# A change to a kernel

A Trainium2 kernel in Tile. Each change is traced through the code before it is run; then its result is given, and at the end why.

## The inputs

From the reference program:

~~~python
D_MODEL = 1024
BATCH = 1
SEQ = 256
DEPTH = 1
PLE_DIM = 256
HEAD_DIM = 64
D_MIX = D_MODEL
SB_HEADS = D_MIX // 2 // HEAD_DIM
RET_HEADS = D_MIX // 2 // HEAD_DIM
SB_WIDTH = SB_HEADS * HEAD_DIM
RET_WIDTH = RET_HEADS * HEAD_DIM
D_IN = 3 * SB_WIDTH + 4 * RET_WIDTH
Q_BLOCK = 128
RET_CHUNK = 128
ROPE_BASE = 10000.0
N_EXPERTS = 32
TOP_K = 4
D_EXPERT = D_MODEL
SWIGLU_LIMIT = 7.0
SWIGLU_ALPHA = 1.702
MOE_BLOCK = 128
EPS = 1e-6
GRID_W = 64
N_Q_HEADS = 8
N_KV_HEADS = 2
Q_PER_KV = N_Q_HEADS // N_KV_HEADS
ATTN_WIDTH = N_Q_HEADS * HEAD_DIM
KV_WIDTH = N_KV_HEADS * HEAD_DIM
ROPE_THETA = 10000.0
AXIAL_DIM = HEAD_DIM // 2
SSD_D_INNER = D_MODEL
SSD_HEADDIM = 64
SSD_HEADS = SSD_D_INNER // SSD_HEADDIM
SSD_GROUPS = 2
SSD_HEADS_PER_GROUP = SSD_HEADS // SSD_GROUPS
SSD_STATE = 128
CONV_K = 5
CHUNK = 128
CONV_CH = SSD_D_INNER + 2 * SSD_GROUPS * SSD_STATE
N_BRANCH = 2
D_FF = ((8 * D_MODEL // 3 + 255) // 256) * 256
D_IN_PROJ = sum(IN_SPLITS)
def setup_inputs(seed=0):
    out = dict(first_inputs(seed))
    for name, value in second_inputs(seed + 1).items():
        if name != "x":
            out[name + "_2"] = value
    return out
def setup_inputs(seed=0):
    import zlib
    import numpy as np
    out = dict(_drawn_inputs(seed))
    spreads = {}
    factors = {'sb_q_gain': 2.984,
     'b_up_gate': 4.549,
     'b_down': 5.169,
     'g_ple_norm': 8.0,
     'q_norm_2': 8.0,
     'k_norm_2': 8.0,
     'conv_b_2': 2.752}
    for name, (base, spread) in spreads.items():
        noise = np.random.default_rng([zlib.crc32(name.encode()), seed]).standard_normal(out[name].shape)
        drawn = base * np.exp(spread * noise) if base else spread * noise
        out[name] = __import__('jax').numpy.asarray(drawn.astype(out[name].dtype))
    for name, factor in factors.items():
        out[name] = (out[name] * factor).astype(out[name].dtype)
    return out
~~~

## The kernel

This version passes the check below. Parts that the changes do not touch are left out, as marked.

~~~python
import math
from contextlib import ExitStack
import numpy as np
import concourse.bass as bass
import concourse.tile as tile
from concourse import mybir
from concourse.masks import make_identity
F32 = mybir.dt.float32
F32R = mybir.dt.float32r
I32 = mybir.dt.int32
AF = mybir.ActivationFunctionType
ALU = mybir.AluOpType
AX = mybir.AxisListType
PSUM = bass.MemoryType.PSUM
P = 128
D = 1024
T = 256
EPS = 1e-6
NEG = -1e30
SLOTS = 64
CAP = 64
G = 4
STEPS1 = dict(qa=5.5, ka=11.36, decays=11, qb=17.5, columns=20, kb=20.15, stick=(12, 0.1), ret=(22.27, 1.1),
              gturn=(27, 0.95), gate=(27, 0.1))
STEPS2 = dict(rows=1.15, constants=1, rope=2, chain1=4.08, chain2=7.06, chain3=11.52, conv2=(6.1, 0.55), conv0=(10, 1.01), conv1=(14.0, 0.7),
              bt=12, cb=10.91, xs0=(15.01, 0), states0=17.5, xs1=(18.61, 0.57), k=(18, 0), kturn=21, q=(22.11, 0), qturn=(22.78, 0.65),
              decay=(16.69, 1.2), values=(20.5, 1), states1=29.3, attn=(23.87, 1.42), sigmoid0=(38, 0), gate=(35.49, 1.73),
# ... lines 28 to 31 left out
CW, CB, GMIX, GFFN, GPLE, G1PRE, G2PRE, GSSD, GNG, GNB = 0, 60, 72, 80, 88, 96, 104, 112, 120, 124
# ... lines 33 to 38 left out
def run(gen):
    for _ in gen:
        pass
def weave(steps, pieces, per=1):
    pieces = list(pieces)
    i = 0
    for gen in steps:
        for _ in gen:
            for _ in range(per):
                if pieces and pieces[0][0] <= i:
                    pieces.pop(0)[1]()
            i += 1
    for _, f in pieces:
# ... lines 52 to 62 left out
class Net:
    def __init__(self, tc, a, out, ctx):
        self.tc, self.nc, self.a, self.out, self.ctx = tc, tc.nc, a, out, ctx
        e = ctx.enter_context
        self.cp = e(tc.tile_pool(name="const", bufs=1))
# ... lines 68 to 75 left out
        self.sm = e(tc.tile_pool(name="small", bufs=2))
    def pool(self, es, name, bufs=1, **kw):
        return es.enter_context(self.tc.tile_pool(name=name, bufs=bufs, reuse_waits="tile", **kw))
# ... lines 79 to 90 left out
    def slot(self, w, n, pieces=1):
# ... lines 92 to 97 left out
        else:
            t = self.turn().rearrange("p i c f -> p (i c f)") if o[0] is self.ring else o[0].tile([P, 4096], F32, name="raw", tag=o[1])
            if pieces == 1:
# ... lines 101 to 105 left out
        for i, t in enumerate(ts):
# ... lines 107 to 118 left out
    def split(self, raw, c, n=512, kc=2):
        hi = self.wsp.tile([P, 2, 512], F32R, name="whi")
        lo = self.wsp.tile([P, 2, 512], F32R, name="wlo")
        self.hilo(hi[:, :kc, :n], lo[:, :kc, :n], raw[:, c:c + kc, :n])
        return hi, lo
# ... lines 124 to 127 left out
    def ahead_of(self, es, parts, feat, rms):
        raws = [self.chunk([w[half(i)] for w in parts]) for i in range(2)]
        units = [self.split(raws[0], 0)]
        def between(n):
            if n < 2:
                units.append(self.split(raws[n], 2 - 2 * n))
            else:
                self.r = rms()
        feat(between)
# ... lines 137 to 139 left out
    def lin(self, xh, xl, w, pool, ps, k0=0, nk=None, tag="lin", done=None, pre=(), last=None):
        nc = self.nc
        K, n = w.shape
        kn = K // P
        nk = nk or kn
        if not ps:
            ps.extend(pool.tile([P, 512], F32, name=f"ps_{tag}", tag=tag) for _ in range(2))
        units = []
        for c0 in range(0, kn, 4):
            kc = min(4, kn - c0)
            raw = pre[0][c0 // 4] if pre and c0 // 4 < len(pre[0]) else self.chunk([w[c0 * P:(c0 + kc) * P]])
            for c1 in range(0, kc, 2):
                units.append((k0 + c0 + c1, *(pre[1].pop(0) if pre and pre[1] else self.split(raw, c1, n))))
# ... lines 153 to 155 left out
                with ExitStack() as es:
                    for b in range(2):
                        xs = blk(b)
                        for k1, hi, lo in units:
                            for c in range(2):
                                k = k1 + c
                                nc.tensor.matmul(ps[b][:, :n], xh[:, k, xs], hi[:, c, :n], start=k == 0, stop=False)
                                nc.tensor.matmul(ps[b][:, :n], xh[:, k, xs], lo[:, c, :n], start=False, stop=False)
                                i = nc.tensor.matmul(ps[b][:, :n], xl[:, k, xs], hi[:, c, :n], start=False, stop=k == nk - 1)
# ... lines 165 to 172 left out
    def lin_t(self, xh, xl, parts, pool, tag="lin", done=None, pre=()):
        nc = self.nc
        nk = parts[0].shape[0] // P
        ps = [pool.tile([P, 2, T], F32, name=f"pt_{tag}", tag=tag) for _ in range(2)]
        for c0 in range(0, nk, 4):
            raw = pre[0][c0 // 4] if pre and c0 // 4 < len(pre[0]) else self.chunk([w[c0 * P:c0 * P + 512] for w in parts])
            for c1 in (0, 2):
                hi, lo = pre[1].pop(0) if pre and pre[1] else self.split(raw, c1)
                for c in range(2):
                    k = c0 + c1 + c
                    for j in range(4):
                        o = ps[j // 2][:, j % 2, :]
                        cs = blk(j)
                        nc.tensor.matmul(o, hi[:, c, cs], xh[:, k, :], start=k == 0 and j % 2 == 0, stop=False, skip_group_check=True)
                        nc.tensor.matmul(o, hi[:, c, cs], xl[:, k, :], start=False, stop=False, skip_group_check=True)
                        nc.tensor.matmul(o, lo[:, c, cs], xh[:, k, :], start=False, stop=k == nk - 1, skip_group_check=True)
# ... lines 189 to 191 left out
    def feat(self, x, gcol, hi, lo, pool, tag="m", between=None):
        for n in range(2):
            self.feat_half(x, gcol, hi, lo, pool, n, tag, between)
    def feat_half(self, x, gcol, hi, lo, pool, n, tag="m", between=None):
        nc = self.nc
        pools = pool if type(pool) is tuple else ((pool, tag),) * 2
        ps = [p.tile([P, 4, P], F32, name=f"tr_{t}", tag=t) for p, t in pools]
        for b in range(2):
            for c in range(4):
                nc.tensor.transpose(ps[b][:, c, :], x[:, b, blk(4 * n + c)], self.ident)
        with ExitStack() as es:
            if n == 1 and between:
                for ins in self.last:
                    es.enter_context(self.tc.issue_after(ins))
            for c in range(4):
                k = 4 * n + c
                g = self.gc[:, gcol + k:gcol + k + 1]
                for b in range(2):
                    i = nc.scalar.activation(hi[:, k, blk(b)], ps[b][:, c], AF.Copy, scale=g)
                    j = nc.vector.scalar_tensor_tensor(lo[:, k, blk(b)], ps[b][:, c], g, f32(hi[:, k, blk(b)]), ALU.mult, ALU.subtract)
                if c == PINC:
                    pin = i.ins, j.ins
                if between and (n, c) in BT:
                    with self.tc.issue_after(j.ins):
                        between(BT.index((n, c)))
        self.last, self.pin = (i.ins, j.ins), pin
# ... lines 218 to 237 left out
    def gain_row(self, ap, pool):
        nc = self.nc
        row = pool.tile([1, D], F32, name="growrow")
        nc.scalar.dma_start(row, ap)
        g = pool.tile([P, D], F32, name="growall")
        nc.gpsimd.partition_broadcast(g, row, channels=P)
# ... lines 244 to 255 left out
    def start(self):
        nc, cp, a = self.nc, self.cp, self.a
        nc.scalar.preload_act_table_set("natural_log_exp_and_others")
        self.xt = cp.tile([P, 2, D], F32, name="xt")
# ... lines 260 to 262 left out
        for n in range(2):
            for b in range(2):
                nc.sync.dma_start(self.xt[:, b, half(n)], a["x"][0][blk(b), half(n)])
# ... lines 266 to 269 left out
        self.raw1 = self.chunk([w[512:1024, 0:512]])
# ... lines 271 to 282 left out
    def columns(self, g8, pool, tag):
        ps = pool.tile([P, 8], F32, name="pvec8", tag=tag)
        self.nc.tensor.transpose(ps, g8, self.ident[:8, :8])
        self.nc.vector.tensor_copy(self.gc[:, GMIX:GMIX + 8], ps)
    def small_loads(self, pool):
# ... lines 288 to 309 left out
        for t, n in ((self.dtb, "dt_bias"), (self.alog, "a_log")):
            for i, d in enumerate("fb"):
                ap = a[f"{n}_{d}_2"]
                q.dma_start(t[:, i * 16:i * 16 + 16], bass.AP(tensor=ap.tensor, offset=ap.offset, ap=[[0, P], [1, 16]]))
        self.dskip = self.rows("d_skip_2", 16)
    def dma_start(self, out, in_):
        self.later.append(lambda: self.nc.sync.dma_start(out, in_))
    def more_columns(self, pool, tag):
        ps = pool.tile([P, P], F32, name="pvec", tag=tag)
        self.nc.tensor.transpose(ps, self.vec, self.ident)
        self.nc.vector.tensor_copy(self.gc[:, 0:GMIX], ps[:, 0:GMIX])
        self.nc.vector.tensor_copy(self.gc[:, GMIX + 8:], ps[:, GMIX + 8:])
        g = self.gc[:, GFFN:GFFN + 8].unsqueeze(2).to_broadcast([P, 8, 32])
        self.nc.gpsimd.tensor_tensor(self.wr, self.wr, g, op=ALU.mult)
    def trig(self, pool):
# ... lines 325 to 328 left out
        nc.gpsimd.iota(pi, pattern=[[0, 1]], base=0, channel_multiplier=1)
# ... lines 330 to 335 left out
        row = pool.tile([P, 2], F32, name="row")
        for b in range(2):
            nc.vector.tensor_scalar(row[:, b:b + 1], ge, 2.0 * b, None, ALU.add)
# ... lines 339 to 341 left out
        for i, v in enumerate(list(f1) + list(f2)):
            nc.gpsimd.memset(inv[:, i:i + 1], float(v))
        ang = pool.tile([P, 2, 64], F32, name="ang")
        for b in range(2):
            nc.vector.tensor_scalar(ang[:, b, 0:32], inv[:, 0:32], pos[:, b:b + 1], None, ALU.mult)
            nc.vector.tensor_scalar(ang[:, b, 32:48], inv[:, 32:48], row[:, b:b + 1], None, ALU.mult)
# ... lines 348 to 361 left out
        self.cos = cp.tile([P, 2, 64], F32, name="cos")
        nc.scalar.activation(self.sin, ang, AF.Sin)
        ca = pool.tile([P, 2, 64], F32, name="ca")
        nc.vector.scalar_tensor_tensor(ca, ang, -1.0, ang, ALU.mult, ALU.min)
        nc.vector.tensor_scalar(ca, ca, math.pi / 2, None, ALU.add)
        nc.scalar.activation(self.cos, ca, AF.Sin)
    def mixer(self, g8):
        nc, a, tc, xt = self.nc, self.a, self.tc, self.xt
        with ExitStack() as es:
# ... lines 371 to 384 stand in the diff
            for f in self.later[:6]:
                f()
            self.later = self.later[6:]
            r1 = self.rms(xt, p1.tile([P, 2], F32, name="r1"))
            w = a["w_in"][0]
            mh = p1.tile([P, 8, T], F32R, name="mixh")
            ml = p1.tile([P, 8, T], F32R, name="mixl")
            rope, K = {}, {}
            dv = self.big.tile([P, 2, 8, T], F32, name="dv", tag="g4")
# ... lines 394 to 411 left out
            def masks():
# ... lines 413 to 415 left out
                ntri = p1.tile([P, P], F32, name="ntri")
                nc.gpsimd.memset(ntri, -1.0)
                nc.gpsimd.affine_select(ntri, ntri, pattern=[[-1, P]], compare_op=ALU.is_ge, fill=0.0, base=0, channel_multiplier=1)
                nones = p1.tile([P, P], F32, name="nones")
                nc.gpsimd.memset(nones, -1.0)
# ... lines 421 to 424 left out
                K.update(bones=bones, ntri=ntri, nones=nones)
            def decays():
                dif_i = p2.tile([P, T], I32, name="dif_i", tag="gy2")
                nc.gpsimd.iota(dif_i, pattern=[[1, T]], base=0, channel_multiplier=-1)
                dif = p2.tile([P, T], F32, name="dif", tag="gy", bufs=4)
                nc.gpsimd.tensor_copy(dif, dif_i)
                nc.gpsimd.affine_select(dif, dif, pattern=[[1, T]], compare_op=ALU.is_ge, fill=-NEG, base=0, channel_multiplier=-1)
                dec = dv[:, 0]
                lg = np.log(np.float32(1.0) - np.float32(2.0) ** (np.float32(-5.0) - np.arange(8, dtype=np.float32)))
                for h in range(8):
                    nc.scalar.activation(dec[:, h, :], dif, AF.Exp, scale=float(lg[h]))
                K["dec"] = dec
            def group(col, done, **kw):
                return self.lin(xh, xl, w[:, half(col)], pl, [], done=done, **kw)
            def heads(rope_n, name, gc=None):
                q_ = []
                o = "qk".index(name[0]) * 4
                qT = turned["ab".index(name[1])][:, o:o + 4]
                def done(ps):
                    for b in range(2):
                        q = p2.tile([P, 8, 64], F32, name="hq", bufs=4)
                        nc.scalar.activation(q.rearrange("p h d -> p (h d)"), ps[b], AF.Copy, scale=r1[:, b:b + 1])
                        sq = p2.tile([P, 8, 64], F32, name="hsq")
                        nc.scalar.activation(sq.rearrange("p h d -> p (h d)"), ps[b], AF.Square, scale=r1[:, b:b + 1])
# ... lines 449 to 452 left out
                        if rope_n:
                            rc, rs = rope[rope_n]
                            sw = p2.tile([P, 8, 64], F32, name="hsq")
                            for hf in range(2):
                                s = slice(hf * 32, hf * 32 + 32)
                                o = slice((1 - hf) * 32, (1 - hf) * 32 + 32)
                                nc.vector.tensor_tensor(sw[:, :, s], q[:, :, o], rs[:, b, s].unsqueeze(1).to_broadcast([P, 8, 32]), op=ALU.mult)
                            nc.vector.tensor_tensor(q, q, rc[:, b, :].unsqueeze(1).to_broadcast([P, 8, 64]), op=ALU.mult)
                            nc.vector.tensor_tensor(q, q, sw, op=ALU.add)
# ... lines 462 to 468 stand in the diff
                            nc.scalar.activation(qT[:, :, blk(b)], pt, AF.Copy, scale=gc())
                        else:
                            nc.scalar.copy(qT[:, :, blk(b)], pt)
                return qT, done, turn
            vs = dv[:, 1].rearrange("p c t -> p (c t)").rearrange("p (i b f) -> p i b f", i=2, b=2)
            def plain(i, centre=False):
                v = vs[:, i]
                def done(ps):
                    for b in range(2):
                        nc.scalar.activation(v[:, b, :], ps[b], AF.Copy, scale=r1[:, b:b + 1])
                        if centre:
                            h = v[:, b, :].rearrange("p (h d) -> p h d", d=64)
                            m = self.sm.tile([P, 8], F32, name="hss")
                            nc.vector.tensor_reduce(m, h, AX.X, ALU.add)
# ... lines 483 to 500 stand in the diff
            qb, qb_done, qb_turn = heads("ret_q", "qb")
            kb, kb_done, kb_turn = heads("ret_k", "kb")
            vb, vb_done = plain(1, True)
            rg = p1.tile([P, 2, 512], F32, name="rg")
            def rg_done(ps):
                for b in range(2):
                    g = p2.tile([P, 512], F32, name="hq", bufs=4)
                    nc.scalar.activation(g, ps[b], AF.Copy, scale=r1[:, b:b + 1])
                    e = p2.tile([P, 512], F32, name="hsq")
                    nc.scalar.activation(e, g, AF.Abs)
                    nc.scalar.activation(e, e, AF.Exp, scale=-1.0)
                    nc.scalar.activation(e, e, AF.Ln, bias=1.0)
                    nc.vector.scalar_tensor_tensor(e, g, 0.0, e, ALU.min, ALU.subtract)
                    nc.scalar.activation(e, e, AF.Exp)
# ... lines 515 to 544 stand in the diff
                self.hilo(mh[:, c, :], ml[:, c, :], py)
            def stick(i):
                for f, c in ((stick1, i), (stick2, i - 1), (stick3, i - 2)):
                    if 0 <= c < 4:
# ... lines 549 to 564 stand in the diff
                y2 = p2.tile([P, T], F32, name="gy2")
                nc.scalar.activation(y2, py, AF.Square)
                pv = py_.tile([P, T], F32, name="pv", tag="y")
                nc.tensor.matmul(pv, K["bones"], y2, start=True, stop=True)
                nc.scalar.activation(y2, pv, AF.Ln, bias=self.epsc)
                nc.scalar.activation(y2, y2, AF.Exp, scale=-0.5)
                R["y2", c] = y2
            def ret4(c):
                y = p2.tile([P, T], F32, name="gy", bufs=4)
                nc.vector.tensor_tensor(y, R["py", c], R["y2", c], op=ALU.mult)
                nc.vector.tensor_scalar(y, y, self.gc[:, GNG + c:GNG + c + 1], self.gc[:, GNB + c:GNB + c + 1], ALU.mult, ALU.add)
                R["y", c] = y
            def gate_turn(i):
                pg = pl.tile([P, 2, T], F32, name="pg", tag="lin")
                for c in range(2):
                    for b in range(2):
                        nc.tensor.transpose(pg[:, c, blk(b)], rg[:, b, blk(2 * i + c)], self.ident)
                g = p2.tile([P, 2, T], F32, name="hq", bufs=4)
                nc.scalar.copy(g, pg)
                R["g", i] = g
            def ret5(c):
                y = R["y", c]
                nc.vector.tensor_tensor(y, y, R["g", c // 2][:, c % 2], op=ALU.mult)
                self.hilo(mh[:, 4 + c, :], ml[:, 4 + c, :], y)
            def ret(i):
                for k, f in enumerate((ret1, ret2, ret3, ret4)):
                    if 0 <= i - k < 4:
                        f(i - k)
            po = [[], []]
            def wout(hf, done=None):
                for n in range(2):
                    yield from self.lin(mh, ml, a["w_out"][0][half(hf), half(n)], pl, po[n], k0=4 * hf, nk=8,
                                        done=(lambda ps, n=n: done(n, ps)) if done else None)
            def add(n, ps):
# ... lines 599 to 605 stand in the diff
                      (t["columns"], lambda: self.more_columns(py_, "y")), (t["kb"], kb_turn)]
            pieces += [(row("stick", i), lambda i=i: stick(i)) for i in range(6)]
            pieces += [(row("ret", i), lambda i=i: ret(i)) for i in range(7)]
            pieces += [(row("gturn", i), lambda i=i: gate_turn(i)) for i in range(2)]
            pieces += [(max(row("ret", c + 4), row("gate", c)), lambda c=c: ret5(c)) for c in range(4)]
            pieces.sort(key=lambda p: p[0])
            weave([group(0, qa_done, pre=pre), group(1, ka_done, pre=(self.raws, [])), group(2, va_done), group(3, qb_done), group(4, kb_done),
                   group(5, vb_done), group(6, rg_done), wout(0)], pieces, per=20)
            with ExitStack() as e1:
                for i, _ in enumerate(wout(1, add)):
                    if i == 1:
                        e1.enter_context(tc.issue_after(self.mm))
    def moe(self, stop=None):
        nc, a, tc, xt = self.nc, self.a, self.tc, self.xt
        NG = 32 // G
        with ExitStack() as es:
            b1 = self.pool(es, "moe1")
            hn = b1.tile([P, 2, D], F32, name="hn")
# ... lines 624 to 629 left out
            p_up = self.pool(es, "psup", 2, space=PSUM)
            p_h = self.pool(es, "psh", 2, space=PSUM)
            p_y = self.pool(es, "psy", 2, space=PSUM)
            p_m = self.pool(es, "psm", 2, space=PSUM)
# ... lines 634 to 639 left out
            S, SG, XST, CG, Y, H, U = {}, {}, {}, {}, {}, {}, {}
            extra = []
            flat = lambda t: t.rearrange("p e s -> p (e s)")
            def select(g):
                es_ = slice(g * G, g * G + G)
                S[g] = [b1.tile([P, G, SLOTS], F32, name=f"S{b}") for b in range(2)]
                SG[g] = [b1.tile([P, G, SLOTS], F32, name=f"SG{b}") for b in range(2)]
                XST[g] = (self.big if g % 2 else b1).tile([P, 8, G, SLOTS], F32, name="xst", tag="g3" if g % 2 else "xst")
                for b in range(2):
                    nc.vector.tensor_tensor(S[g][b], iota.unsqueeze(1).to_broadcast([P, G, SLOTS]),
                                            posm[:, b, es_].unsqueeze(2).to_broadcast([P, G, SLOTS]), op=ALU.is_equal)
            def select_gates(g):
                es_ = slice(g * G, g * G + G)
                for b in range(2):
                    nc.gpsimd.tensor_tensor(SG[g][b], S[g][b],
                                            gates[:, b, es_].unsqueeze(2).to_broadcast([P, G, SLOTS]), op=ALU.mult)
            def gather(g, k2):
                ps = p_m.tile([P, 2, G, SLOTS], F32, name="pg", tag="m")
                for kk in range(2):
                    for b in range(2):
                        nc.tensor.matmul(flat(ps[:, kk]), hn[:, b, blk(2 * k2 + kk)], flat(S[g][b]), start=b == 0 and kk == 0, stop=b == 1, skip_group_check=True)
# ... lines 661 to 666 left out
            def gather1(k):
                o = p_m.tile([P, G, SLOTS], F32, name="pg1", tag="m")
                for b in range(2):
                    nc.tensor.matmul(flat(o), hn[:, b, blk(k)], flat(S[0][b]), start=b == 0, stop=b == 1)
                turn_out(0, k, o, k % 2)
            def turn_out(g, k, o, on):
# ... lines 673 to 675 left out
                else:
                    nc.scalar.activation(x, o, AF.Copy, scale=gain)
# ... lines 678 to 685 left out
            def normed(n):
                o = lambda b: hn[:, b, half(n)].rearrange("t (j c p) -> t j c p", j=2, c=2)
                i = lambda b: xt[:, b, half(n)].rearrange("t (j p c) -> t j c p", j=2, c=2)
                nc.scalar.activation(o(0), i(0), AF.Copy, scale=r[:, 0:1])
                nc.gpsimd.tensor_scalar(o(1), i(1), r[:, 1:2], 0.0, ALU.mult, ALU.add)
            def up(ex, ahead=None):
                xst, i = XST[ex // G], ex % G
                ps = [p_up.tile([P, 512], F32, name="pu") for _ in range(2)]
                for k in range(8):
# ... lines 695 to 699 left out
                    for j in range(2):
                        for q in range(2):
                            nc.tensor.matmul(ps[j][q * 64:q * 64 + 64], xst[:, k, i], raw[:, half(2 * q + j)], start=k == 0, stop=k == 7, skip_group_check=True)
# ... lines 703 to 708 left out
            def act(ex):
                u = U.pop(ex)
                hT = b1.tile([P, 8, SLOTS], F32, name="hT31", tag="xst") if ex == 31 else b2.tile([P, 8, SLOTS], F32, name="hT")
                for j in range(2):
# ... lines 713 to 721 left out
                    nc.scalar.activation(sg, gl, AF.Sigmoid, scale=1.702)
# ... lines 723 to 726 left out
            def down(ex):
                hT = H.pop(ex)
                py = p_y.tile([P, 512], F32, name="py", tag="y")
                for k in range(8):
                    if k % 4 == 0:
                        raw = self.slot(a["w_down"][0, ex][k * P:k * P + 512], 4, 2 if ex == 31 and k else 1)
                    for n in range(2):
                        i = nc.tensor.matmul(py[n * 64:n * 64 + 64], hT[:, k], raw[k % 4][:, half(n)], start=k == 0, stop=k == 7, skip_group_check=True)
# ... lines 735 to 739 left out
                nc.scalar.copy(y[:, 0], py[0:64])
                nc.vector.tensor_copy(y[:, 1], py[64:128])
            def combine(c, last=False):
                for n in range(2):
                    for b in range(2):
# ... lines 745 to 747 left out
                        s = xt[:, b, half(n)]
                        nc.vector.tensor_tensor(s, s, po, op=ALU.add)
            with tc.manual_schedule(engines={mybir.EngineType.PE, mybir.EngineType.SP}):
# ... lines 751 to 761 left out
                for ex in range(1, 32):
                    g, i = ex // G, ex % G
                    if ex == 20:
                        self.retire = lambda: extra.append(self.ple_proj(p_m, gates))
# ... lines 766 to 798 left out
    def ple_proj(self, p_m, gates):
        nc, a, xt = self.nc, self.a, self.xt
# ... lines 801 to 810 left out
        def steps():
# ... lines 812 to 830 left out
            for n in range(2):
                for b in range(2):
                    po = p_m.tile([P, 512], F32, name="pbd", tag="m")
                    nc.tensor.matmul(po, gT[:, blk(b)], bd[:, half(n)], start=True, stop=True)
                    s = xt[:, b, half(n)]
# ... lines 836 to 838 left out
    def more_tokens(self, flag, posm, gates, hn, b1, ring3, p_up, p_m):
        nc, a, tc, xt = self.nc, self.a, self.tc, self.xt
        more = nc.values_load(flag[0:1, 0:1], min_val=0, max_val=1)
        with tc.If(more > 0, label="more"):
# ... lines 843 to 855 left out
            with tc.For_i(0, 32, 1) as ev:
# ... lines 857 to 862 left out
                for f in range(8):
                    v = []
                    for i in range(2):
                        wt = ring3.tile([P, 8, P], F32, name="wtf", tag="r0")
                        for c in range(2):
                            nc.sync.dma_start(wt[:, c::2], wu[:, :, c, blk(8 * i + f)])
                        ps = p_up.tile([P, T], F32, name="pf", tag="pu")
                        for k in range(8):
                            nc.tensor.matmul(ps, wt[:, k], xT[:, k], start=k == 0, stop=k == 7)
                        t = b1.tile([P, T], F32, name="hf", tag=("S1", "SG1")[i])
                        nc.vector.tensor_scalar(t, ps, bc[:, 8 * i + f:8 * i + f + 1], 7.0, ALU.add, ALU.min)
                        v.append(t)
                    nc.scalar.activation(ha[:, f], v[0], AF.Sigmoid, scale=1.702)
# ... lines 876 to 878 left out
                for n in range(2):
                    pb = [p_m.tile([P, 512], F32, name="pfd", tag="m") for _ in range(2)]
                    for k in range(8):
                        if k % 2 == 0:
                            wt = ring3.tile([P, 2, 512], F32, name="wdf", tag="r0")
                            nc.sync.dma_start(wt, wd[:, k:k + 2, half(n)])
                        for b in range(2):
                            nc.tensor.matmul(pb[b], ha[:, k, blk(b)], wt[:, k % 2], start=k == 0, stop=k == 7)
                    for b in range(2):
                        nc.vector.scalar_tensor_tensor(xt[:, b, half(n)], pb[b], gc[:, b:b + 1], xt[:, b, half(n)], ALU.mult, ALU.add)
    def turn_half(self, n, pool, tag):
        if n == 0:
            self.rT = self.big.tile([P, 8, T], F32, name="rT", tag="g3")
            self.ss = self.sm.tile([P, 2, 2], F32, name="ss4")
        for b in range(2):
            self.turn_quarter(n, b, pool, tag)
    def turn_quarter(self, n, b, pool, tag, both=False):
        nc, xt = self.nc, self.xt
        nc.scalar.activation(self.junk, xt[:, b, half(n)], AF.Square, accum_out=self.ss[:, b, n:n + 1])
        ps = pool.tile([P, 4, P], F32, name="ptr", tag=tag)
        for c in range(4):
            nc.tensor.transpose(ps[:, c, :], xt[:, b, blk(4 * n + c)], self.ident)
# ... lines 901 to 904 left out
    def route(self, b1, b2, p_h, p_y, p_m, gates, posm, iota, bT, flag):
        nc, a, tc, xt = self.nc, self.a, self.tc, self.xt
        with ExitStack() as es:
            pl = self.pool(es, "route")
# ... lines 909 to 911 left out
            nc.gpsimd.iota(io_i, pattern=[[1, SLOTS]], base=1, channel_multiplier=0)
# ... lines 913 to 916 left out
            nc.gpsimd.affine_select(ustr, self.ones, pattern=[[1, P]], compare_op=ALU.is_gt, fill=0.0, base=0, channel_multiplier=-1)
# ... lines 918 to 923 left out
            if self.rT is None:
                self.turn_half(0, p_y, "y")
# ... lines 926 to 928 left out
            def logits(n, b):
                for j in range(4):
                    k = 4 * n + j
                    nc.tensor.matmul(p4[j * 32:j * 32 + 32, blk(b)], self.wr[:, k], rT[:, k, blk(b)], start=n == 0 and b == 0, stop=n == 1, skip_group_check=True)
# ... lines 933 to 944 left out
            for b in range(2):
                nc.tensor.matmul(pr[:, b], l4[:, blk(b)], id4, start=b == 0, stop=True, skip_group_check=True)
            ex = gt
            m8 = pl.tile([P, 2, 8], F32, name="m8")
            cg = pl.tile([P, 2], F32, name="cgt")
# ... lines 950 to 954 left out
            nc.vector.tensor_tensor(gt, lg, wide(m8[:, :, 3:4]), op=ALU.is_gt)
# ... lines 956 to 970 left out
            nc.tensor.matmul(pp[:, 1], self.ones, sel[:, 0], start=False, stop=True, skip_group_check=True)
            nc.vector.scalar_tensor_tensor(posm, pp, 1.0, sel, ALU.add, ALU.mult)
            yield r
            nm = pl.tile([P, 2], F32, name="nm")
            sm = pl.tile([P, 2], F32, name="smx")
            nc.vector.tensor_scalar(nm, m8[:, :, 0], -1.0, None, ALU.mult)
            for b in range(2):
                nc.scalar.activation(ex[:, b], lg[:, b], AF.Exp, bias=nm[:, b:b + 1])
# ... lines 979 to 982 left out
            m = pl.tile([P, 1], F32, name="om")
# ... lines 984 to 987 left out
            mr = pl.tile([1, 1], F32, name="omr")
# ... lines 989 to 991 left out
    def ple(self, pools):
        nc, a, xt = self.nc, self.a, self.xt
        p1, p2, pw, pm = pools
        skipped = [self.turn()[:, 0, 0, 0:1] for _ in range(2)]
# ... lines 996 to 998 left out
        xh, xl = xhl[:, 0], xhl[:, 1]
        w = a["w_ple_gate"][0]
        def done(n, ps):
            for b in range(2):
                gt = p2.tile([P, 512], F32, name="gt", tag="hT")
                s = xt[:, b, half(n)]
                nc.scalar.activation(gt, ps[b], AF.Sigmoid, scale=r[:, b:b + 1])
                nc.vector.tensor_tensor(gt, gt, self.pj[:, b, half(n)], op=ALU.mult)
                nc.vector.tensor_tensor(s, s, gt, op=ALU.add)
        with ExitStack() as es:
            r, pre = self.ahead_of(es, [w[:, half(0)]], lambda f: self.feat(xt, GPLE, xh, xl, pm, between=f),
                                   lambda: self.rms(xt, p1.tile([P, 2], F32, name="rple", tag="rple")))
            for t in skipped:
                nc.gpsimd.tensor_copy(t, r[:, 0:1])
            for n, (pool, tag) in enumerate(pw):
                run(self.lin(xh, xl, w[:, half(n)], pool, [], tag=tag, done=lambda ps, n=n: done(n, ps), pre=() if n else pre))
    def broadcast_rows(self, r, pool, p2, pm, name, tag="m"):
        nc = self.nc
        dg = p2.tile([P, 2, P], F32, name="diag", tag="t1", bufs=4)
# ... lines 1018 to 1022 left out
        R = pool.tile([P, T], F32, name=name)
# ... lines 1024 to 1029 left out
    def post_norm(self, grow, tiles):
        nc, xt = self.nc, self.xt
# ... lines 1032 to 1050 left out
    def mixer2(self):
        nc, a, tc, xt = self.nc, self.a, self.tc, self.xt
        with ExitStack() as es:
# ... lines 1054 to 1056 left out
            py_ = self.pool(es, "psyD", 1, space=PSUM)
            pm = self.pool(es, "psmD", 4, space=PSUM)
# ... lines 1059 to 1061 left out
            xh = p1.tile([P, 8, T], F32R, name="xh", tag="xh")
            xl = p1.tile([P, 8, T], F32R, name="xl", tag="xl")
            ss = self.squares(xt, 0, self.sm.tile([P, 2, 2], F32, name="ss4"))
            r, pre = self.ahead_of(es, [w[:, 2816:3328]], lambda f: self.feat(xt, G1PRE, xh, xl, pm, between=f),
# ... lines 1066 to 1084 left out
                at = p1.tile([64, 4, P], F32R, name="at")
# ... lines 1086 to 1122 left out
                nc.vector.tensor_tensor(o, ps, K["R"].unsqueeze(1).to_broadcast([P, 2, T]), op=ALU.mult)
# ... lines 1124 to 1162 left out
            bias = p1.tile([P, 2, 2, 16], F32, name="bias")
# ... lines 1164 to 1181 left out
            def chain1():
                tc.keep_in_program_order(nc.scalar.preload_act_table_set("natural_log_exp_and_others"))
                pt = pm.tile([P, 2, 32], F32, name="pdt", tag="m")
# ... lines 1185 to 1188 left out
                t = p2.tile([P, 4, 2, 32], F32, name="sp", tag="t1", bufs=4)
# ... lines 1190 to 1228 left out
            qT = p1.tile([P, 4, T], F32, name="qT", tag="qT")
            kT = p1.tile([P, 2, T], F32, name="kT")
            vt = p1.tile([P, 2, P], F32, name="vt")
            Q = {}
            def qk_done(name, n):
                def done(ps):
                    for b in range(2):
                        kw = dict(tag="t2", bufs=5) if name == "q" else {}
# ... lines 1237 to 1264 left out
            def q_turn(b):
                pt = pm.tile([P, 4, P], F32, name="pqt", tag="m")
# ... lines 1267 to 1269 left out
            def k_turn():
                pt = pm.tile([P, 2, T], F32, name="pkt", tag="m")
# ... lines 1272 to 1313 left out
            def values(c):
                gg = c // 4
                py = py_.tile([P, 2, T], F32, name="py", tag="y")
# ... lines 1317 to 1329 left out
            def scores(h):
                i, c, kv = h % 2, h // 2, h // 4
                hs = slice(i * 64, i * 64 + 64)
                ps = pm.tile([P, 2, T], F32, name="psc", tag="m")
                for b in range(2):
                    nc.tensor.matmul(ps[:, b], qT[hs, c, blk(b)], kT[hs, kv, :], start=True, stop=True)
                mx = self.sm.tile([P, 2], F32, name="mx")
                nc.vector.tensor_reduce(mx, ps, AX.X, ALU.max)
                nc.vector.tensor_scalar(mx, mx, -0.125, None, ALU.mult)
                pr = p2.tile([P, 2, T], F32, name="prob", tag="E", bufs=4)
                sm = self.sm.tile([P, 2], F32, name="smm")
                for b in range(2):
                    with exps():
                        K["exp"] = nc.scalar.activation(pr[:, b], ps[:, b], AF.Exp, bias=mx[:, b:b + 1], scale=0.125, accum_out=sm[:, b:b + 1])
                nc.vector.reciprocal(sm, sm)
                for b in range(2):
                    nc.scalar.activation(pr[:, b], pr[:, b], AF.Copy, scale=sm[:, b:b + 1])
                Q["p", h] = pr
            def probs(h):
                pr = Q.pop(("p", h))
                pt = pm.tile([P, 2, T], F32, name="ptp2", tag="m")
# ... lines 1351 to 1382 left out
            Y = []
# ... lines 1384 to 1400 left out
            def sum_y(c):
                if c == 0:
                    pss[0] = py_.tile([P, 512], F32, name="pss", tag="y")
                for b in range(2):
                    nc.tensor.matmul(pss[0][:, b:b + 1], Q["y2", c][:, blk(b)], ones[:, 0:1], start=c == 0 and b == 0, stop=c == 7,
                                     skip_group_check=True)
# ... lines 1407 to 1439 left out
            S = STEPS2
            row = lambda n, i: S[n][0] + S[n][1] * i
            pieces = [at(S["rows"], scale_rows), at(S["constants"], constants), at(S["rope"], rope_tables),
# ... lines 1443 to 1466 left out
    def ffn2(self, out=None):
        nc, a, xt = self.nc, self.a, self.xt
        F = 2816
        with ExitStack() as es:
# ... lines 1471 to 1473 left out
            pm = self.pool(es, "psmE", 4, space=PSUM)
            xh = p1.tile([P, 8, T], F32R, name="xh")
            xl = p1.tile([P, 8, T], F32R, name="xl")
            w = a["w_gate_up_2"][0]
            cols = lambda i: [w[:, i * 256:i * 256 + 256], w[:, F + i * 256:F + i * 256 + 256]]
            r, pre = self.ahead_of(es, cols(0), lambda f: self.feat(xt, G2PRE, xh, xl, pm, between=f), lambda: self.rms(xt))
# ... lines 1480 to 1488 left out
                    nc.vector.tensor_tensor(t[j], ps[j], K["R"], op=ALU.mult)
# ... lines 1490 to 1508 left out
            net.big = es.enter_context(tc.tile_pool(name="big", bufs=1))
# ... lines 1510 to 1559 left out
~~~

## The check

Each version is built for the chip and then run in the instruction-level simulator with its race detector on. The run must end, and the outputs must be finite and agree with the reference within bounds. A version can fail by a data race, a semaphore race, a deadlock, NaN or inf, wrong values, a read of memory that it has not written, or a refusal by the build. The simulator fills memory that was never written with NaN and refuses most reads of bytes that still belong to an earlier tile. Tile gives a tile its slot at its first write; tiles of one tag take their slots in the order in which the code first writes them, while other ready work may be reordered; a deadlock over slots is found when the kernel is built.

## Change 1, to the kernel above

~~~diff
--- before.py
+++ after.py
@@ -371,14 +371,14 @@
             p1 = self.pool(es, "mixA")
             p2 = self.pool(es, "mixB", 2)
             pl = self.pool(es, "pslin", 4, space=PSUM)
-            pm = self.pool(es, "psmisc", 3, space=PSUM)
-            py_ = self.pool(es, "psturn", 1, space=PSUM)
+            pz = self.pool(es, "psz", 1, space=PSUM)
+            py_ = self.pool(es, "psturn", 2, space=PSUM)
             self.columns(g8, py_, "y")
             xhl = self.big.tile([P, 2, 8, T], F32R, name="xh", tag="g0")
             xh, xl = xhl[:, 0], xhl[:, 1]
-            self.feat_half(xt, GMIX, xh, xl, ((pm, "m"), (pm, "m")), 0)
+            self.feat_half(xt, GMIX, xh, xl, ((pl, "lin"), (pl, "lin")), 0)
             pre = [self.raw0, self.raw1], [self.split(self.raw0, 2 * n) for n in range(2)]
-            self.feat_half(xt, GMIX, xh, xl, ((pm, "m"), (py_, "y")), 1, between=lambda i: pre[1].append(self.split(self.raw1, 0)))
+            self.feat_half(xt, GMIX, xh, xl, ((py_, "y"), (py_, "y")), 1, between=lambda i: pre[1].append(self.split(self.raw1, 0)))
             for ins in self.pin:
                 es.enter_context(tc.issue_after(ins))
             self.small_loads(p2)
@@ -462,7 +462,7 @@
                         q_.append(q)
                 def turn():
                     for b in range(2):
-                        pt = pm.tile([P, 4, P], F32, name="pt", tag="m")
+                        pt = py_.tile([P, 4, P], F32, name="pt", tag="y")
                         for c in range(4):
                             nc.tensor.transpose(pt[:, c, :], q_[b][:, 2 * c:2 * c + 2, :].rearrange("p h d -> p (h d)"), self.ident)
                         if gc is not None:
@@ -483,18 +483,18 @@
                             nc.vector.scalar_tensor_tensor(h, m.unsqueeze(2).to_broadcast([P, 8, 64]), -1.0 / 64, h, ALU.mult, ALU.add)
                 return v, done
             def scores(kT, qT, c):
-                zs = [pm.tile([P, 512], F32, name="z", tag="m") for _ in range(2)]
+                z = pz.tile([P, 2, 512], F32, name="z", tag="z")
                 hs = [slice(i * 64, i * 64 + 64) for i in range(2)]
                 for i in range(2):
-                    nc.tensor.matmul(zs[i][:, 0:256], kT[hs[i], c, 0:P], qT[hs[i], c, :], start=True, stop=True)
+                    nc.tensor.matmul(z[:, i, 0:256], kT[hs[i], c, 0:P], qT[hs[i], c, :], start=True, stop=True)
                 for i in range(2):
-                    nc.tensor.matmul(zs[i][:, 256:384], kT[hs[i], c, P:T], qT[hs[i], c, P:T], start=False, stop=True, skip_group_check=True)
-                return zs
+                    nc.tensor.matmul(z[:, i, 256:384], kT[hs[i], c, P:T], qT[hs[i], c, P:T], start=False, stop=True, skip_group_check=True)
+                return z
             def values(v, wt, c, py):
                 for n, (o, s) in enumerate(((slice(0, T), slice(0, T)), (slice(P, T), slice(T, 3 * P)))):
                     for i in (1, 0):
                         h = 2 * c + i
-                        nc.tensor.matmul(py[i * 64:i * 64 + 64, o], v[:, n, h * 64:h * 64 + 64], wt[i][:, s], start=n == 0, stop=n == 1)
+                        nc.tensor.matmul(py[i * 64:i * 64 + 64, o], v[:, n, h * 64:h * 64 + 64], wt[:, i, s], start=n == 0, stop=n == 1)
             qa, qa_done, qa_turn = heads(None, "qa", lambda: K["gq8"])
             ka, ka_done, ka_turn = heads(None, "ka", lambda: self.gcol["sb_k"])
             va, va_done = plain(0)
@@ -515,30 +515,29 @@
                     nc.vector.tensor_tensor(rg[:, b, :], g, e, op=ALU.mult)
             S = {}
             def causal(t):
-                t = t.rearrange("p (a q) -> p a q", q=P)[:, 0:3:2, :]
-                nc.gpsimd.affine_select(t, t, pattern=[[0, 2], [1, P]], compare_op=ALU.is_gt, fill=0.0, base=0, channel_multiplier=-1)
+                for i in range(2):
+                    v = t[:, i].rearrange("p (a q) -> p a q", q=P)[:, 0:3:2, :]
+                    nc.gpsimd.affine_select(v, v, pattern=[[0, 2], [1, P]], compare_op=ALU.is_gt, fill=0.0, base=0, channel_multiplier=-1)
             def stick1(c):
-                S[c] = []
-                for z in scores(ka, qa, c):
-                    sp = p2.tile([P, 384], F32, name="sp", bufs=3)
-                    nc.scalar.activation(sp, z[:, 0:384], AF.Abs)
-                    nc.scalar.activation(sp, sp, AF.Exp, scale=-1.0)
-                    nc.scalar.activation(sp, sp, AF.Ln, bias=1.0)
-                    nc.vector.scalar_tensor_tensor(sp, z[:, 0:384], 0.0, sp, ALU.max, ALU.add)
-                    causal(sp)
-                    S[c].append((z, sp))
+                z = scores(ka, qa, c)
+                sp = p2.tile([P, 2, 384], F32, name="sp", bufs=1)
+                nc.scalar.activation(sp, z[:, :, 0:384], AF.Abs)
+                nc.scalar.activation(sp, sp, AF.Exp, scale=-1.0)
+                nc.scalar.activation(sp, sp, AF.Ln, bias=1.0)
+                nc.vector.scalar_tensor_tensor(sp, z[:, :, 0:384], 0.0, sp, ALU.max, ALU.add)
+                causal(sp)
+                S[c] = (z, sp)
             def stick2(c):
-                wts = []
+                z, sp = S[c]
                 kw = dict(start=False, stop=True, skip_group_check=True)
-                for z, sp in S[c]:
-                    nc.tensor.matmul(z[:, 0:256], K["ntri"], sp[:, 0:256], **kw)
-                    nc.tensor.matmul(z[:, P:T], K["nones"], sp[:, 256:384], **kw)
-                    nc.tensor.matmul(z[:, 256:384], K["ntri"], sp[:, 256:384], **kw)
-                    wt = p2.tile([P, 384], F32, name="wt", bufs=4)
-                    nc.scalar.activation(wt, z[:, 0:384], AF.Exp)
-                    causal(wt)
-                    wts.append(wt)
-                S[c] = wts
+                for i in (1, 0):
+                    nc.tensor.matmul(z[:, i, 0:256], K["ntri"], sp[:, i, 0:256], **kw)
+                    nc.tensor.matmul(z[:, i, 256:384], K["ntri"], sp[:, i, 256:384], **kw)
+                    nc.tensor.matmul(z[:, i, P:T], K["nones"], sp[:, i, 256:384], **kw)
+                wt = p2.tile([P, 2, 384], F32, name="wt", bufs=2)
+                nc.scalar.activation(wt, z[:, :, 0:384], AF.Exp)
+                causal(wt)
+                S[c] = wt
             def stick3(c):
                 py = py_.tile([P, T], F32, name="py", tag="y")
                 values(va, S.pop(c), c, py)
@@ -549,16 +548,14 @@
                         f(c)
             R = {}
             def ret1(c):
-                dec = K["dec"]
-                R[c] = []
-                for i, z in enumerate(scores(kb, qb, c)):
-                    h = 2 * c + i
-                    wt = p2.tile([P, 384], F32, name="wt", bufs=4)
-                    nc.vector.tensor_tensor(wt[:, 0:256], z[:, 0:256], dec[:, h, :], op=ALU.mult)
-                    nc.vector.tensor_tensor(wt[:, 256:384], z[:, 256:384], dec[:, h, 0:P], op=ALU.mult)
-                    R[c].append(wt)
+                dec = K["dec"][:, 2 * c:2 * c + 2]
+                z = scores(kb, qb, c)
+                wt = p2.tile([P, 2, 384], F32, name="wt", bufs=2)
+                nc.vector.tensor_tensor(wt[:, :, 0:256], z[:, :, 0:256], dec, op=ALU.mult)
+                nc.vector.tensor_tensor(wt[:, :, 256:384], z[:, :, 256:384], dec[:, :, 0:P], op=ALU.mult)
+                R[c] = wt
             def ret2(c):
-                R["py", c] = pm.tile([P, T], F32, name="py", tag="m")
+                R["py", c] = py_.tile([P, T], F32, name="py", tag="y")
                 values(vb, R.pop(c), c, R["py", c])
             def ret3(c):
                 py = R["py", c]
@@ -599,7 +596,7 @@
                 for b in range(2):
                     nc.vector.tensor_tensor(xt[:, b, half(n)], xt[:, b, half(n)], ps[b], op=ALU.add)
                 if n == 0:
-                    self.turn_half(0, pm, "m")
+                    self.turn_half(0, py_, "y")
             t = STEPS1
             row = lambda n, i: t[n][0] + t[n][1] * i
             pieces = [(0, masks), (1, rope_tables), (t["qa"], qa_turn), (t["ka"], ka_turn), (t["decays"], decays), (t["qb"], qb_turn),
~~~

### Trace

1. Inventory, in the diff's order.
- Pools: `pm` (3 slots) goes. `pz` has 1 slot, `py_` goes from 1 to 2 slots, `pl` keeps 4. Half 0 of `feat_half` uses `(pl, "lin")` twice, and half 1 uses `(py_, "y")` twice.
- `turn`: `pt` moves from tag `m` to tag `y`.
- `scores`: one `z` of [P, 2, 512] replaces two [P, 512] tiles. `values` indexes `wt[:, i, s]`.
- `causal`: a loop over i. `stick1` and `stick2`: `sp` and `wt` become [P, 2, 384], with `bufs=1` and `bufs=2`. The `ntri`/`nones` order changes, and i runs as (1, 0).
- `ret1`: paired operands. `ret2`: `py` moves to `py_`, tag `y`.
- `add`: `turn_half(0, py_, "y")`.

2. PSUM room. `z` holds 2 x 512 x 4 = 4096 bytes per partition, which is 2 banks. The sum is `pl` 4 + `pz` 2 + `py_` 2 = 8 banks of 2 KiB, and the Trainium skill's page on PSUM gives 8. It fits exactly. `z[:, 0]` and `z[:, 1]` each start on a bank, so each matmul output stays in one bank.

3. SBUF room. Old `sp` was 3 x 1536 = 4608 bytes, new is 1 x 3072. Old `wt` was 4 x 1536 = 6144, new is 2 x 3072 = 6144. The use shrinks, so no space refusal arises here.

4. Start-up. `columns` puts `pvec8` in `y`, and its copy to `gc` frees it. Half 0 takes two of four `lin` slots, and the activations and vector ops of that half are their last readers. Half 1 takes `y` twice. With two slots, the first or second of these waits at most for the `pvec8` copy, which needs neither of them. No cycle.

5. Accumulation bits in `z`. For each i, `z[:, i, 0:256]` with `start=True` clears that bank's bits and sets those of columns 0 to 255. Columns 256 to 383 then come with `start=False` onto clear bits and overwrite. In `stick2` all three products use `start=False` onto set bits, so they add. Swapping `nones` on P:T with `ntri` on 256:384 touches disjoint columns, so the sum is unchanged. The two heads use row tiles 0 and 64 but separate banks, so the row-tile collision that the PSUM page warns of does not arise.

6. Shapes and operands. `causal` picks column blocks 0 and 2 of each `t[:, i]`, as before per head, on SBUF tiles only, so GpSimd has no PSUM operand. In `ret1`, `K["dec"][:, 2c:2c+2]` is [P, 2, 256], matching `z[:, :, 0:256]`, and `dec[:, :, 0:P]` is [P, 2, 128], matching columns 256 to 383. Each vector op has one PSUM input. `values` reads `wt[:, i, s]` with s = 0:256 or 256:384, both inside 384.

7. Does one `z` slot lock up the stick pipeline? `stick(0)` writes z0. `stick(1)` calls `stick1(1)` first, whose z1 needs the slot, while z0 is still due for `stick2(0)`. The operations of `stick2(0)` need only z0, sp0, the constants and a `wt` slot, and nothing from z1. Ready work may move ahead of z1's first write, so z0 can be finished and freed. For `sp` with one slot, sp1 waits for `stick2(0)`'s matmuls, which again do not need sp1. Middle trip: z2 waits on `stick2(1)`, independent likewise. Last: `stick(4)` runs `stick2(3)` with no new z. Two `wt` slots hold wt0 and wt1; wt0 is freed by `stick3(0)`, which needs only `va` and a `y` slot. No forced cycle is found there.

8. Tag `y` for the stick part. `stick3` writes `py`, which `self.hilo(mh[:, c, :], ml[:, c, :], py)` reads. The turns write `pt` and copy it out. `more_columns` copies `pvec` out. None of these holders needs a further `y` tile before it is released.

9. Tag `y` for the ret part. Who holds it, and until when? `ret2(c)` writes `R["py", c]`. `ret3(c)` reads it with `nc.scalar.activation(y2, py, AF.Square)`, then allocates `pv = py_.tile([P, T], F32, name="pv", tag="y")`, whose matmul feeds `y2` through `Ln` and `Exp`. The last reader of `R["py", c]` is in `ret4(c)`: `nc.vector.tensor_tensor(y, R["py", c], R["y2", c], op=ALU.mult)`. So `py` c cannot be freed before `pv` c has been written and read.

10. The driver `for k, f in enumerate((ret1, ret2, ret3, ret4))` calls `f(i - k)`. By hand:
- `ret(0)`: `ret1(0)`, no `y` tile.
- `ret(1)`: `ret1(1)`, `ret2(0)` writes py0, in one slot, A.
- `ret(2)`: `ret1(2)`, `ret2(1)` writes py1, slot B; then `ret3(0)` wants pv0.
Tag order is py0, py1, pv0. At pv0, A is held by py0, which waits for `ret4(0)`, which waits for y2 of 0, which waits for pv0. B is held by py1, which waits for `ret4(1)`, which waits for pv1, which comes after pv0 in the tag's order.

11. Can reordering rescue it, as in step 7? pv0 would have to be first written before py1, but first writes of one tag keep code order. Nor can `ret4(0)` run early, since it reads `R["y2", 0]`, whose value comes out of pv0. The `y` users `turn`, `stick3` and `more_columns` all come before `ret(0)` and free none of A or B. A piece falling between `ret2(1)` and `ret3(0)` is impossible, as both are inside one `ret(2)` call.

12. Was this cycle present before? `R["py", c]` then sat in `m` with three slots and pv0 had the only `y` slot. pv0 took `y` freely, `ret4(0)` freed py0, and the z tiles of the next step could wait for it. The separation of the two tags broke the circle; the merge closes it.

13. Remaining place: `turn_half(0, py_, "y")` comes after the ret work and holds `y` only until its copy. Its outcome is beyond the stuck point.

14. Weighing. Space, bits, shapes and the single `z` slot give no fault on the printed lines. The circle py0, pv0 over two `y` slots holds on every schedule, and slots are resolved while the kernel is built. The forecast is a deadlock over slots found at the build, first met in `ret(2)`.

Verdict before the run: it deadlocks (chance of passing: 3 in 100).

### Result

The version deadlocked.

~~~text
DeadlockException: Deadlock detected!
Tile pv_1131 (needed by I-1132, InstMatmult from kernel.py::565) is waiting for a slot of tag 'y' of pool 'psturn' (bufs=2); all of that tag's slots are held by py_1095, py_1124.
Tile raw_1685 (needed by I-1686, InstDMACopy from kernel.py::102) is waiting for a slot of tag 'g4' of pool 'big' (bufs=1); all of that tag's slots are held by dv_216.
Tile whi_1400 (needed by I-1402, InstTensorCopy from kernel.py::125) is waiting for a slot of tag 'whi' (without tag= or offset=, a tile's tag is its name) of pool 'wsplit' (bufs=3); all of that tag's slots are held by whi_1333, whi_1349, whi_1384.
If the tiles on a line above must be live at the same time, raise bufs= for their tag or give some of them another tag.
  line 1553, in kernel: with tile.TileContext(nc, schedule_with_timeline_sim=True) as tc:
~~~

## Trying a fix

Step 10 found this: `pv_1131` is its pv0, and holders `py_1095` and `py_1124` are py0 and py1 in `psturn`'s two `y` slots. A repair must write pv0 before py1; reversing the stages in `ret` does so and keeps the merged tag.

~~~diff
--- before.py
+++ after.py
@@ -585,5 +585,5 @@
                 self.hilo(mh[:, 4 + c, :], ml[:, 4 + c, :], y)
             def ret(i):
-                for k, f in enumerate((ret1, ret2, ret3, ret4)):
+                for k, f in reversed(tuple(enumerate((ret1, ret2, ret3, ret4)))):
                     if 0 <= i - k < 4:
                         f(i - k)
~~~

The tag order becomes py0, pv0, py1, pv1, and so on. At each `pv`, only its own `py` must stay; the previous one can be freed by `ret4`. Each stage still reads what an earlier `ret` call made, and `wt` and `z` are consumed before the next `ret1`. Eight banks remain in use. The waits on `g4` and `whi` are likely consequences; a hidden wait or race in the merged code is the remaining risk. Chance of passing: 85 in 100.

The patched version passed the check.

The run confirms that the reversed stages build and pass; the patched version was not run on a chip. It cures the fault and keeps the whole change. It gives up having py1 placed before pv0. "A repair must write pv0 before py1" is too strong: before the change py1 came first, harmlessly, because `pv` had another tag. That the `g4` and `whi` waits are consequences is borne out by the pass, since the patch changes neither tag; how they hang on pv0 rests partly on left-out lines.

## Why change 1 failed

The deciding rule is that tiles of one tag are first written in code order, and each holds its slot until its last reader. It comes from how Tile gives out slots, which is settled while the kernel is built. Before the change, `R["py", c]` lay in `m` with three slots and `pv` in another tag, so neither waited on the other's slot.

On a chip. The build stops while the instructions are being ordered, so no program exists and nothing reaches a chip.

The trace in hindsight. The forecast of a deadlock was right. Steps 9 to 11 decided it, and they hold. Step 7 followed only the stick users of `wt`, though `ret1` shares that tag; the patched version keeps these sizes and passes, so its conclusion holds. Step 13 said `turn_half` holds `y` only until its copy, which rests on lines left out after the transposes. The pass settles the doubts of steps 2 to 8 on space, bits and the single `z` slot, since the patch leaves those parts alone.

To carry over. When a change merges tiles of different lifetimes into one tag, list that tag's first writes in code order across the pipelined stages. Check that, at each new tile that finds every slot held, some holder can be released without that tile or a later one of the tag.
